# A change to a kernel

A Trainium2 kernel in raw Bass. Each change is traced through the code before it is run; then its result is given, and at the end why.

## The inputs

From the reference program:

~~~python
D_MODEL = 1024
BATCH = 1
SEQ = 256
DEPTH = 2
DEC_BATCH = 8
DEC_SEQ = 4
PAST_LEN = 1024
PAGE_SIZE = 128
HEAD_DIM = 64
ROT_DIM = HEAD_DIM // 4
ROPE_THETA = 500000.0
NORM_EPS = 1e-6
SCALE = HEAD_DIM ** -0.5
NEG_INF = -1e30
TINY = 1e-30
FORCE = 1e9
DIL_PATTERNS = ((128, 1), (512, 4), (2048, 16))
N_DIL = len(DIL_PATTERNS)
A_HEADS = 8
A_KV = 2
A_REP = A_HEADS // A_KV
A_WIDTH = A_HEADS * HEAD_DIM
A_QBLOCK = 128
B_WIDTH = D_MODEL // 2
CONV_W = 3
C_HEADS = 8
C_KV = 2
C_REP = C_HEADS // C_KV
C_WIDTH = C_HEADS * HEAD_DIM
CMP_LEN = 32
CMP_STRIDE = 16
CMP_HIDDEN = 2 * HEAD_DIM
SLC_BLOCK = 64
SLC_TOP = 16
WIN_C = 512
BAND = 128
C_QBLOCK = 64
N_NSA_ROWS = 4
N_BRANCH = 3
IN_NAMES = tuple(n for n, _ in IN_SPLITS)
IN_OFFSETS = tuple(int(v) for v in np.cumsum([w for _, w in IN_SPLITS])[:-1])
N_IN = sum(w for _, w in IN_SPLITS)
kernel_name = 'hybrid_dilated_conv_nsa_decoder_step'
~~~

The reference program's inputs, by name, type and shape:

~~~text
x_prompt: float32 [1, 256, 1024]
x_sample: float32 [8, 4, 1024]
cache_dil1_kv: float32 [2, 8, 128, 2, 2, 64]
cache_dil4_kv: float32 [2, 8, 512, 2, 2, 64]
cache_dil16_kv: float32 [2, 8, 1024, 2, 2, 64]
cache_win_kv: float32 [2, 8, 512, 2, 2, 64]
state_conv: float32 [2, 8, 2, 512]
cache_nsa_kv: float32 [2, 80, 128, 4, 2, 64]
page_table: int32 [8, 8]
norm_g: float32 [2, 1024]
w_in: float32 [2, 1024, 9752]
conv_w: float32 [2, 3, 512]
cmp_pe_k: float32 [2, 32, 64]
cmp_pe_v: float32 [2, 32, 64]
cmp_wk1: float32 [2, 2048, 128]
cmp_wk2: float32 [2, 128, 64]
cmp_wv1: float32 [2, 2048, 128]
cmp_wv2: float32 [2, 128, 64]
w_up_a: float32 [2, 512, 1024]
w_up_b: float32 [2, 512, 1024]
w_up_c: float32 [2, 512, 1024]
w_out: float32 [2, 1024, 1024]
final_norm_g: float32 [1024]
~~~

## The kernel

This version passes the check below. Parts that the changes do not touch are left out, as marked.

~~~python
import concourse.bass as bass
from concourse import mybir
import collections
import itertools
import numpy as np
FP32 = mybir.dt.float32
BF16 = mybir.dt.bfloat16
I32 = mybir.dt.int32
R32 = mybir.dt.float32r
ALU = mybir.AluOpType
ACT = mybir.ActivationFunctionType
AX = mybir.AxisListType
P = 128
D_MODEL = 1024
KT = D_MODEL // P
DEPTH = 2
SEQ = 256
REQ = 8
NEW = 4
NS = REQ * NEW
T = SEQ + NS
PROMPT_STORES = 3
POOL_PAGES = 15
POOL_PAGES_FIRST = 8
NEW_STORES = 3
PAST = 1024
PAGE = 128
PAGES = PAST // PAGE
HD = 64
HALF_ROT = 8
THETA = 500000.0
KV = 2
REP = 4
HEADS = KV * REP
EPS = 1e-6
NEG = -1e30
SCALE = HD ** -0.5
WIDTH = 512
WT = WIDTH // P
CMP_LEN, CMP_STRIDE, SLC = 32, 16, 64
NCP = (SEQ - CMP_LEN) // CMP_STRIDE + 1
NROW = (SEQ // 2 + 16) // 8
POS_ROW = SEQ // 2 // 8
NCS = (PAST - CMP_LEN) // CMP_STRIDE + 1
NBLK = PAST // SLC
NPH = (REQ * PAGES * 5) // 4
D1, D4, D16, WIN = 128, 512, 1024, 512
K16 = D16 // 16 * NEW
HB = 2
RB = REQ // HB
PARTS = (P, P, NS)
TOK0 = (0, P, 2 * P)
G_TOK = 7
KEYED = ("d1", "d4", "d16", "win", "slc")
NK = len(KEYED)
VW = NK * P
VCOL = {n: P * i for i, n in enumerate(KEYED)}
A_TYPES = ("d1", "d4", "d16")
FILLS_BANK = (("A", 0, REP - 1), ("A", 1, REP - 1), ("C", 1, REP - 1))
TILES = [("k", t) for t in KEYED] + [("cmp", 0), ("cmp", 1)] + [("q", t, r) for t in range(4) for r in range(REP)] + \
        [("v", t) for t in KEYED]
V_SLC = TILES.index(("v", "slc"))
V_FIRST, K_SLC = TILES.index(("v", "d1")), TILES.index(("k", "slc"))
RAW_AFTER = {("q", 2, 0): ("k", 0, 1), ("q", 3, 0): ("q", 0, 1), ("v", "d1"): ("q", 1, 1), ("v", "slc"): ("k", 1, 0)}
ROPE_AT = {4: ("k", 0, 0), 5: ("k", 1, 0), 7: ("k", 0, 1)} | {9 + 4 * t + 2 * h: ("q", t, h) for t in range(4) for h in range(2)}
NORM_AT = {10 + 2 * i: i for i in range(KT)}
MIX = P + K16 + 3 * NS
S_MIX, S_WIN = D4, D4 + MIX
S_WNEW = S_WIN + WIN
S_SNEW = S_WNEW + NS
S_SLC = S_SNEW + NS
S_CMP = S_SLC + PAST
S_ALL = S_CMP + 64
MASK_COLS = dict(a=3 * 256, c=256, cmp0=256, cmp1=256, sd4=D4, smix0=MIX, smix1=MIX, swin=WIN,
                 smisc0=P, smisc1=P)
def mask_at():
    at, out = 0, {}
    for name, n in MASK_COLS.items():
        out[name] = (at, at + n)
        at += n
    return out, at
class Now:
    layer = 0
def of_layer(key, layer):
    return (Now.layer if layer is None else layer, key)
class Signal:
    def __init__(self, nc, name, keys, by=1):
        self.sem, self.by, self.name = nc.alloc_semaphore(name), by, name
        self.place = {k: i + 1 for i, k in enumerate(keys)}
        assert len(self.place) == len(keys), name
        self.raised = 0
    def inc(self, key, layer=None):
        self.raised += 1
        assert self.place[of_layer(key, layer)] == self.raised, (self.name, key)
        return self.sem, self.by
    def at(self, key, layer=None):
        return self.sem, self.by * self.place[of_layer(key, layer)]
class Ring:
    def __init__(self, nc, name, keys, n, by=1, parts=lambda key: 1, free=True, first=0, given=(), restart=False,
                 slots=None):
        self.n, self.by, self.keys = n, by, list(keys)
        assert len(set(self.keys)) == len(self.keys), name
        self.full = [nc.alloc_semaphore(f"{name}{b}_full") for b in range(n)]
        self.free = [nc.alloc_semaphore(f"{name}{b}_free") for b in range(n)] if free else None
# ... lines 105 to 115 left out
    def buf(self, key, layer=None):
        return self.slot[of_layer(key, layer)]
    def fill(self, key, layer=None):
        return self.full[self.buf(key, layer)], self.by
    def is_full(self, key, layer=None):
        return self.full[self.buf(key, layer)], self.by * self.fills[of_layer(key, layer)]
    def release(self, key):
        k = of_layer(key, None)
        assert k not in self.released, k
        self.released.add(k)
        return self.free[self.slot[k]], 1
    def is_free(self, key):
        return self.free[self.buf(key)], self.nth[of_layer(key, None)] - 1
    def is_used(self, key, layer=None):
        return self.free[self.buf(key, layer)], self.nth[of_layer(key, layer)]
    def before(self, key):
        return self.last[of_layer(key, None)]
def wait(eng, sem_value):
    if sem_value[1] > 0:
        eng.wait_ge(*sem_value)
def prompt_units():
    return [(br, qt, r) for br in "AC" for qt in range(2) for r in range(REP)]
FEATS = [("za", kt) for kt in range(WT)] + [("zc", kt) for kt in range(WT)] + \
        [(kind, kt) for kt in range(WT) for kind in ("h", "c", "b", "zb")]
def unit_types(u):
    br, qt, _ = u
    if br == "C":
        return [("slc", "win")]
    return [A_TYPES] if qt == 0 else [A_TYPES[0:2], A_TYPES[2:3]]
def unit_chunks(u):
    return [(t, kb) for types in unit_types(u) for t in types for kb in range(u[1] + 1)]
def unit_turns(u):
    pieces = [(i, g) for i in range(len(unit_chunks(u))) for g in range(KV)]
    return [pieces[j:j + 4] for j in range(0, len(pieces), 4)]
def turns_in(u, part):
    n = len(unit_turns(u))
    return range(min(n, 2)) if part == 0 else range(2, n)
def steps(layer):
    out = []
    def splits(item, *quarters):
        return [(kind, item, q) for q in quarters for kind in ("round", "split")]
    def of_tile(kind, n):
        return (kind, ("tok", n // 4) if n < len(TILES) else ("feat", 0), n % 4)
    def tile_splits(*places):
        return [of_tile(kind, n) for n in places for kind in ("round", "split")]
    for i in range(len(TILES)):
        out.append(("proj", i))
        if i == 0:
            out += [of_tile("split", 2), of_tile("round", 3)]
            if layer == 0:
                out += [("square", 3), of_tile("split", 3)] + [("square", z) for z in range(4, KT)]
            else:
                out += [of_tile("split", 3), ("root",), ("rots",)]
        elif i < 4:
            out += tile_splits(*({1: (4,), 2: (5, 6), 3: (7,)}, {1: (4, 5), 2: (6,), 3: (7,)})[layer][i])
        else:
            out += tile_splits(i + 4)
        if (layer, i) == (0, 3):
            out += [("root",), ("rots",)]
        if i == (2 if layer else 5):
            out.append(("rnt",))
        for kind, z in (("nround", i - 1), ("nlow", i - 2), ("norm", i)):
            if z in NORM_AT:
                out.append((kind, NORM_AT[z]))
        if i in ROPE_AT:
            out.append(("rope",) + ROPE_AT[i])
        if i == TILES.index(("cmp", 1)):
            out.append(("pairs",))
    out += [("vturn", 1), ("vturn", 2), ("gc",), ("vturn", 3), ("vturn", 0)]
    units, feats, late = prompt_units(), list(FEATS), []
    def next_feat():
        n = len(FEATS) - len(feats)
        return [("feat",) + feats.pop(0)] + ([("pages", 0)] if n == 20 else [("pages", 1), ("pages", 2)] if n == 23 else [])
    coming = {kind: iter(range(4, len(FEATS))) for kind in ("round", "split")}
    def ahead(kind):
        return [(kind, ("feat", n // 4), n % 4) for n in itertools.islice(coming[kind], 1)]
    tail = lambda i: [("pturn", units[i], 1)] if i >= 0 and len(unit_turns(units[i])) > 2 else []
    pieces = [(hb, kind, bp, lh) for hb in range(HB) for kind in range(2) for bp in range(2) for lh in range(2)]
    begun = iter(pieces)
    begin = lambda: [(kind,) + z for z in itertools.islice(begun, 1) for kind in ("pround", "psplit")]
    w1_split = lambda kind, part: [("wround", kind, part), ("wsplit", kind, part)]
    blocks = {(0, 1): [("gates",)], (10, 0): [("ghid",)],
              (11, 0): [("ghidt",)], (12, 0): [("gkc",)], (13, 0): [("cscore", 0)], (14, 0): [("cturn", 0)],
              (10, 1): w1_split(0, 0), (11, 1): w1_split(0, 1),
              (14, 1): [("cpv", 0), ("gateC", 0)], (15, 0): [("cscore", 1)] + begin(), (15, 1): begin()}
    for i, u in enumerate(units):
        out.append(("score", u, 0))
        if i == 0:
            out.append(("gct",))
        second = (lambda kind: ahead(kind)) if i % 2 else (lambda kind: [])
        out += tail(i - 2) if u[0] == "C" else []
        out += ahead("round") + ahead("split")
        if len(unit_types(u)) == 2:
            out += next_feat() + tail(i - 2) + second("round") + [("score", u, 1)] + second("split") + late
        else:
            out += [("exp", u)] + next_feat() + (tail(i - 2) if u[0] == "A" else []) + second("round") + late + \
                [("scale", u)] + second("split")
        late = []
# ... lines 214 to 228 left out
    def piece():
        z = next(done)
        post = [("hpost",) + z[0:3]] if z[3] and z[0:3] != (1, 1, 1) else []
        return [("hid",) + z] + post + begin()
# ... lines 233 to 242 left out
           [("vc", 0), ("spv", 0, "win"), ("sturn", 1, "d4")] + piece() + \
           [("spv", 1, "d4"), ("sturn", 1, "mix"), ("imp", 0)] + piece() + \
           [("impsum", 0), ("spv", 1, "mix"), ("sturn", 1, "anew")] + piece() + \
           [("spv", 1, "anew"), ("soA", 1)] + piece() + [("kc", 1)] + piece() + \
           [("sgateA", 1), ("sscore", 1, "win")] + piece() + \
           [("sscore", 1, "cmp"), ("sexp", 1, "cmp"), ("sscore", 0, "slc0"), ("sscore", 0, "slc1"), ("sexp", 0, "slc")] + piece()
    out += [("cmpt", 1), ("sturn", 0, "cnew"), ("sscore", 1, "new"), ("hpost", 1, 1, 1), ("sturn", 0, "slc0"), ("imp", 1),
            ("spv", 0, "cnew"), ("vc", 1)] + splits(("gate", 0, 0), 0) + \
           [("sturn", 0, "slc1"), ("sexp", 1, "win"), ("impsum", 1)] + \
           [("sscore", 1, "slc0"), ("sscore", 1, "slc1"), ("sturn", 1, "win"), ("sexp", 1, "slc")] + splits(("gate", 0, 0), 1) + \
           [("gate", 0, 0, 0), ("spv", 1, "win"), ("spv", 0, "slc0")] + splits(("gate", 0, 0), 2) + \
           [("gate", 0, 0, 1), ("spv", 0, "slc1"), ("sturn", 1, "cnew"), ("soC", 0)] + splits(("gate", 0, 0), 3) + \
           [("sturn", 1, "slc0"), ("spv", 1, "cnew"), ("gate", 0, 0, 2), ("sturn", 1, "slc1"), ("sgateC", 0),
            ("osplit", 0), ("spv", 1, "slc0")] + splits(("up", 0, 0), 0, 1) + \
           [("gate", 0, 0, 3), ("spv", 1, "slc1")] + splits(("up", 0, 0), 2, 3) + splits(("gate", 0, 1), 0) + \
# ... lines 258 to 276 left out
def start(layer, i):
    return [(layer, ("start", i))] + [(layer, ("square", i))] * (layer > 0)
def program_steps():
    halves = lambda layer, q: [(layer, (kind, ("tok", 0), q)) for kind in ("round", "split")]
    starts = [start(0, i) for i in range(KT)]
    out = sum(starts[0:4], []) + halves(0, 0) + sum(starts[4:], []) + [(0, ("square", 0))] + halves(0, 1)
    out += [(0, ("square", 1)), (0, ("square", 2)), (0, ("round", ("tok", 0), 2))]
    for layer in range(DEPTH):
        out += steps(layer)
        for i in range(KT):
            out += [(layer, ("down", i // 4, i % 4))] + start(layer + 1, i)[::-1 if layer + 1 == DEPTH else 1]
            if 2 <= i < 6:
                out += [(layer, (kind, ("down", 1), i - 2)) for kind in ("round", "split")]
            elif i == 6 and layer + 1 < DEPTH:
                out += halves(layer + 1, 0) + halves(layer + 1, 1)
            elif i == 7 and layer + 1 < DEPTH:
                out.append((layer + 1, ("round", ("tok", 0), 2)))
    return out + [(DEPTH, ("root",)), (DEPTH, ("spread",))] + [(DEPTH, ("y", i)) for i in range(KT // 2)]
def trunk_program(nc, a, o):
    ALL = program_steps()
    STEPS = [s for layer, s in ALL if layer == 0]
    LAYERS = range(DEPTH)
    UNITS = prompt_units()
    MASK, NMASK = mask_at()
    SBUF_BASE = -(-nc.sbuf_base // 32) * 32
    of = lambda *kinds: [s for s in STEPS if s[0] in kinds]
    all_of = lambda *kinds: [(layer, s) for layer, s in ALL if s[0] in kinds]
    layered = lambda keys: [(layer, k) for layer in LAYERS for k in keys]
    place, row_end = {}, [0]
    def sb(name, shape, dt=FP32):
        place[name] = row_end[0]
        n = int(np.prod(shape[1:])) * (2 if dt == BF16 else 4)
        row_end[0] += -(-n // 32) * 32
        return nc.alloc_sbuf_tensor_at(name, shape, dt, offset=SBUF_BASE + place[name])
    def rounded(name, shape, tail="_r"):
        return nc.alloc_sbuf_tensor_at(name + tail, shape, R32, offset=SBUF_BASE + place[name])
# ... lines 313 to 364 left out
    ROWS = NROW - 1
# ... lines 366 to 370 left out
    PT = sb("PT", [P, 2, 768])
# ... lines 372 to 412 left out
    def col(at, n=1):
        return small[:, at:at + n]
# ... lines 415 to 426 left out
    least, which, hitv, dropv = col(173), col(174), col(176, 16), col(192, 16)
    slcx = col(208, 3)
    sgt = sb("sgt", [P, HB, 3, HEADS])
    ps = [nc.alloc_psum_tensor(f"bank{i}", [P, 512], FP32) for i in range(8)]
    pj_keys = []
    tr_keys, sc_keys, o_keys, pt_keys = [], [], [], []
    for layer, s in ALL:
# ... lines 434 to 454 left out
    PJ = Ring(nc, "proj_bank", pj_keys, 2)
    TR = Ring(nc, "turn_bank", tr_keys, 2)
    SC = Ring(nc, "score_bank", sc_keys, 2)
    O = Ring(nc, "out_bank", o_keys, 2)
    PTR = Ring(nc, "probT", pt_keys, 3, free=False)
# ... lines 460 to 466 left out
    big_keys = [("tok", g) for g in range(G_TOK)] + [("feat", i) for i in range(6)]
    for hb in range(HB):
        big_keys += [("kA", hb), ("win", hb), ("vA", hb)]
    BIG = Ring(nc, "big", layered(big_keys), 3, by=16, free=False, first=2, given=[(0, ("tok", 0))], restart=True)
    gate_keys = [("gate", fh, i) for fh in range(2) for i in range(3)] + [("down", nh) for nh in range(2)]
    up_keys = [("up", fh, i) for fh in range(2) for i in range(3)]
    GW = Ring(nc, "gate_weights", layered(gate_keys), 2, by=16, free=False, restart=True)
    UW = Ring(nc, "up_weights", layered(up_keys), 2, by=16, free=False, restart=True)
    loads = big_keys[0:-3] + [("kA", 1), ("vA", 1), ("win", 1), gate_keys[0]] + up_keys[0:2] + gate_keys[1:2]
    for gk, uk in zip(gate_keys[2:], up_keys[2:]):
        loads += [gk, uk]
    loads += gate_keys[-2:]
    assert sorted(loads) == sorted(big_keys + gate_keys + up_keys)
    def ring_of(k):
        return GW if k in gate_keys else UW if k in up_keys else BIG
    plain = big
    def bigb(k, big=big):
        if k in up_keys:
            return big[2][:, 2048 * UW.buf(k):2048 * (UW.buf(k) + 1)]
        if k == gate_keys[0]:
            return (paged if big is plain else paged_r)[1][:, :]
        return big[ring_of(k).buf(k)][:, :]
    def low(k):
        return bigb(k, big_r)
    def halves_of(k):
        return {(2, UW.buf(k, 0))} if k in up_keys else set() if k == gate_keys[0] else {(ring_of(k).buf(k, 0), h) for h in range(2)}
    def place_used_by(layer, k):
        sooner = [(z, j) for z in range(layer + 1) for j in (loads if z < layer else loads[0:loads.index(k)])]
        latest = {half: [z for z in sooner if half in halves_of(z[1])][-1:] for half in halves_of(k)}
        return sorted({z[0] for z in latest.values() if z}, key=sooner.index)
    split_keys = [k for k in big_keys if k[0] in ("tok", "feat")]
    def high_buf(k):
        return (gate_keys if k in gate_keys else split_keys).index(k) % 2
    def high(k):
        if k in up_keys:
            return kvp_r[:, 1 - UW.buf(k), :]
        return paged_r[high_buf(k)][:, :]
    FIRST_GATE = [qTC_high[:, :], kvp_r[:, 1, 0:1024], kvp_r[:, 0, 0:1024], kvp_r[:, 0, 1024:2048]]
    def high_part(k, q):
        return FIRST_GATE[q] if k == gate_keys[0] else split_part(high(k), k, q)
    def split_part(z, k, q):
        n = z.shape[1] // 4
        return z[:, n * q:n * (q + 1)]
    def high_used_by(layer, k):
        for keys in (gate_keys, up_keys, split_keys):
            if k in keys and keys.index(k) >= 2:
                return layer, keys[keys.index(k) - 2]
        if k in split_keys and layer:
            return layer - 1, gate_keys[-2 + high_buf(k)]
        return None
# ... lines 517 to 519 left out
    PAGE_PLACES = [paged[0], paged[1], big[0], long]
    PAGE_SLOTS = {("cmp", 0, 0): 1, ("cmp", 1, 0): 0, ("cmp", 0, 1): 1, ("cmp", 1, 1): 0, ("slc", 0, 1): 2,
                  ("slc", 0, 0): 1, ("slc", 1, 0): 0, ("slc", 1, 1): 3}
    HALF = RB * PAGES // 2
    def page_share(key, z):
        n = POOL_PAGES_FIRST if key[0:3] == ("cmp", 0, 0) else POOL_PAGES
        return [i for i in range(HALF * key[3], HALF * (key[3] + 1)) if (i % 2 == 0 and i < 2 * n) == (z == 0)]
    PG = [Ring(nc, f"pages_{who}", layered(page_keys), 8, by=16, parts=lambda key, z=z: len(page_share(key, z)),
               free=False, slots=lambda key: 2 * PAGE_SLOTS[key[0:3]] + key[3])
          for z, who in enumerate(("pool", "sp"))]
    def page_parts(piece):
        hb, kind, bp, lh = piece
        low = piece_rows(paged_r[PAGE_SLOTS[("cmp", kind, hb)]], piece)
        high = page_high[PIECES.index(piece) % 2].rearrange("p (m n) -> p m n", m=16)
        return [z.rearrange("p m (l n) -> p m l n", l=4) for z in (high, low)]
    def piece_rows(z, piece):
        _, _, bp, lh = piece
        rows = z[:, 2048 * bp:2048 * (bp + 1)].rearrange("p (m n) -> p m n", m=16)
        return rows[:, :, 64 * lh:64 * (lh + 1)]
    def piece_high(piece):
        return page_high[PIECES.index(piece) % 2].rearrange("p (m n) -> p m n", m=16)
    def pgb(key):
        return PAGE_PLACES[PAGE_SLOTS[key[0:3]]][:, :].rearrange("p (b g n) -> p b g n", b=RB, g=PAGES)
# ... lines 543 to 556 left out
    ROPED = [s[1:] for s in of("rope")]
# ... lines 558 to 567 left out
    HIDDEN = [s[0:4] for s in of("ghidt", "hid") if s[0] == "ghidt" or s[4] == 1]
    PIECES = [s[1:] for s in of("hid")]
    half_done = sig("half_of_hidden_done", [z for z in PIECES if z[3] == 0])
    pages_rounded, pages_split = sig("pages_rounded", PIECES), sig("pages_split", PIECES)
    w1_rounded, w1_split = (sig(n, [s[1:] for s in of("wround")]) for n in ("w1_rounded", "w1_split"))
# ... lines 573 to 585 left out
    dchain = nc.alloc_semaphore("dve_link")
    stored, stored_new = nc.alloc_semaphore("prompt_stored"), nc.alloc_semaphore("new_stored")
    copied = nc.alloc_semaphore("caches_copied")
    x_in = [nc.alloc_semaphore(f"x{i}_in") for i in range(KT // 2)]
    first_in = [nc.alloc_semaphore(f"first_weights{q}_in") for q in range(4)]
    g_in, const_in, late_in = [nc.alloc_semaphore(n) for n in ("norm_g_in", "constants_in", "late_constants_in")]
    x_kept = nc.dram_tensor("x_kept", [P, KT, T], FP32).ap()
    x_stored, x_back = nc.alloc_semaphore("x_stored"), nc.alloc_semaphore("x_back")
    set_up, y_ready, y_out = [nc.alloc_semaphore(n) for n in ("set_up", "y_ready", "y_out")]
    tanhs = [s for s in STEPS if s[0] == "gate" or (s[0] == "feat" and s[1][0] == "z")]
    tanh_slot = {s: i % 4 for i, s in enumerate(tanhs)}
    def tanh_free(s):
        i = tanhs.index(s)
        if i < 4:
            return None
        before = tanhs[i - 4]
        return PJ.is_used(before if before[0] == "feat" else ("up",) + before[1:])
    def pt_full(key):
        return TR.is_used(key + (len(unit_turns(key[1])) - 1,) if key[0] == "pturn" else key)
    def unit_used(u):
        return O.is_full(("o",) + u[0:2]) if u in FILLS_BANK else pv_done.at(("pv", u))
    def pt_used(layer, key):
        if key[2] == "slc1":
            return O.is_full(("o", "s", key[1]), layer)
        return pv_done.at(("spv",) + key[1:], layer)
    def pt_free(key):
        before = PTR.before(key)
        return pt_used(*before) if before else (None, 0)
    def big_used(layer, key):
        kind = key[0]
# ... lines 616 to 626 left out
    def pages_used(layer, key):
        kind, which, hb, h = key
        if kind == "cmp":
            return PJ.is_full(("hid", hb, which, h), layer)
        return O.is_full(("o", "s", hb), layer) if which else SC.is_full(("sscore", hb, "slc1"), layer)
    SROWS = {"d4": (("A",), [(P * c, P) for c in range(4)]),
# ... lines 633 to 638 left out
    SOFT = {"A": (0, 0, S_WIN, "mix"), "cmp": (1, S_CMP, 64, "cmp"), "win": (2, S_WIN, WIN + NS, "new"),
            "slc": (3, S_SNEW, NS + PAST, "slc1")}
    def conv_window(y):
        return y[:, SEQ + 2:SEQ + 2 + 6 * REQ].rearrange("p (b t) -> p b t", t=6)
    CONSTS = [(rot_c[:, :], a["rot_c"]), (rot_s[:, :], a["rot_s"]), (ident[:, :], a["ident"])]
    LATE = [(page_no[:, :], a["page_table"]), (identb[:, :], a["identb"]), (masks[:, :], a["masks"]),
# ... lines 645 to 647 left out
    def page_numbers(queue, z):
        queue.wait_ge(late_in, 16 * len(LATE))
        return [{i: queue.value_load(page_no[0:1, hb * RB * PAGES + i:hb * RB * PAGES + i + 1], min_val=0,
                                     max_val=NPH - 1) for h in range(2) for i in page_share(("cmp", 1 - z, hb, h), z)}
                for hb in range(HB)]
    def load_pages(queue, key, z, numbers):
        kind, which, hb, h = key
        if kind == "cmp" and hb == 0:
            queue.wait_ge(*big_used(Now.layer, split_keys[which - 2]))
        elif key[0:3] == ("slc", 0, 1):
            queue.wait_ge(*big_used(Now.layer, ("kA", 1)))
        elif key[0:3] == ("slc", 1, 1):
            queue.wait_ge(*PJ.is_full(("hid", 1, h, 1)))
        else:
            queue.wait_ge(*pages_used(*PG[z].before(key)))
        for i in page_share(key, z):
            b, g = divmod(i, PAGES)
            src = a["pool"][Now.layer, bass.ds(numbers[hb][i], 1), :, which + 2 * (kind == "slc"), :]
            queue.dma_start(pgb(key)[:, b, g, :], src.rearrange("a p n -> (a p) n")).then_inc(*PG[z].fill(key))
    with nc.Block() as block:
        @block.sync
        def _(sp):
            Now.layer = 0
            def load_x(i):
                sp.dma_start(x[:, 2 * i:2 * i + 2, :], a["x"][:, 2 * i:2 * i + 2, :]).then_inc(x_in[i], 16)
            def load_first(q):
                sp.dma_start(split_part(bigb(("tok", 0)), ("tok", 0), q), split_part(a["w_tok"][0, 0], ("tok", 0), q))\
                    .then_inc(first_in[q], 16)
            load_x(0)
            load_x(1)
            load_first(0)
            sp.wait_ge(x_in[0], 16)
            load_x(2)
            load_x(3)
            for q in range(1, 4):
                load_first(q)
            for dst, src in CONSTS:
                sp.dma_start(dst, src).then_inc(const_in, 16)
            for layer in LAYERS:
                Now.layer = layer
                n_copies = 0
                copies = [(n, b) for n in ("dil1", "dil4", "dil16", "win") for b in range(REQ)]
                def copy_cache(name, b):
                    old, new = a["cache_" + name], o["kept_" + name]
                    n = old.shape[2]
                    src = old[layer, b, NEW:n, :].rearrange("n c -> (n c)").rearrange("(s e) -> s e", s=16)
                    dst = new[layer, b, 0:n - NEW, :].rearrange("n c -> (n c)").rearrange("(s e) -> s e", s=16)
                    sp.dma_start(dst, src).then_inc(copied, 16)
                for key in loads:
                    if (layer, key) == (0, ("feat", 0)):
                        numbers = page_numbers(sp, 1)
                    at_key = {("vA", 0): both("cmp", 0, 0), ("kA", 1): both("cmp", 1, 0), ("vA", 1): both("cmp", 0, 1),
                              ("win", 1): both("cmp", 1, 1),
                              ("gate", 0, 0): both("slc", 0, 1) + both("slc", 0, 0) + [("slc", 1, 1, 0)],
                              ("up", 0, 0): both("slc", 1, 0) + [("slc", 1, 1, 1)]}
                    for page_key in at_key.get(key, []):
                        load_pages(sp, page_key, 1, numbers)
                    if key == ("gate", 0, 0):
                        sp.wait_ge(*pages_used(layer, ("slc", 0, 0, 1)))
                    elif key == ("gate", 0, 2):
                        sp.wait_ge(*pages_used(layer, ("slc", 0, 1, 1)))
                    elif key == ("gate", 1, 0):
                        sp.wait_ge(*PJ.is_full(("hid", 1, 0, 1)))
                        sp.dma_start(x[:, :, :], a["x"] if layer == 0 else x_kept).then_inc(x_back, 16)
                    for user in place_used_by(layer, key):
                        sp.wait_ge(*big_used(*user))
                    if (layer, key) == (0, ("tok", 0)):
                        continue
# ... lines 716 to 730 left out
                    elif kind == "gate":
                        dst, src = buf[:, :], a["w_gate"][layer, key[1], key[2]]
                    elif kind == "up":
                        dst, src = buf, a["w_up"][layer, key[1], key[2]]
                    else:
                        dst, src = buf[:, :], a["w_out"][layer, key[1]]
                    sp.dma_start(dst, src).then_inc(*ring_of(key).fill(key))
                    if kind == "tok":
                        while layer_loads:
                            sp.dma_start(*layer_loads.pop(0)).then_inc(layer_in.sem, 16)
                    if key == ("feat", 5):
                        sp.wait_ge(*SC.is_full(("score", ("A", 1, REP - 1), 1, KV - 1)))
                        sp.dma_start(long[:, :], a["w1"][layer]).then_inc(*w1_in.inc("all"))
                    if n_copies < len(copies) and key not in (("tok", 0), ("tok", 1)):
                        for _ in range(3 if kind == "feat" else 2):
# ... lines 746 to 749 left out
            for i in range(KT // 2):
                sp.wait_ge(y_ready, i + 1)
                sp.dma_start(o["y"][:, 2 * i:2 * i + 2, :], xnT[:, 2 * i:2 * i + 2, :]).then_inc(y_out, 16)
            sp.wait_ge(copied, 16 * DEPTH * len(copies))
            sp.wait_ge(y_out, 16 * (KT // 2))
        @block.gpsimd
        def _(pool):
            pool.wait_ge(*BIG.is_full(("tok", 1), 0))
            for dst, src in LATE:
                pool.dma_start(dst, src).then_inc(late_in, 16)
            numbers = page_numbers(pool, 0)
            def store(dst, src, done=stored_new):
                pool.dma_start(dst, src).then_inc(done, 16)
                return 1
            n_stores, n_new = 0, 0
            for layer, s in ALL:
                Now.layer = layer
                k = s[0]
                if (layer, s) == (1, ("root",)):
                    pool.wait_ge(*PJ.is_used(("down", 1, 3), 0))
                    pool.dma_start(x_kept, x[:, :, :]).then_inc(x_stored, 16)
                elif s == ("rope", "k", 0, 1):
# ... lines 772 to 802 left out
        def _(pe):
            mm = nc.tensor.matmul
            def precise(out, lhs, rhs, n, weights, quarter, ready=None):
                pe.wait_ge(*split_done.at(("split", weights, quarter)))
                for c in range(n):
                    if ready:
                        pe.wait_ge(*ready(c))
                    (lh, ll), (rh, rl) = lhs(c), rhs(c)
                    for i, (l, r) in enumerate(((lh, rh), (lh, rl), (ll, rh))):
                        last = mm(out, l, r, start=(c == 0 and i == 0), stop=(c == n - 1 and i == 2))
                return last
            def parts_of(key, q4):
                n = WT if key in up_keys else KT
                return [z.rearrange("p (k n) -> p k n", k=n) for z in (high_part(key, q4), split_part(low(key), key, q4))]
            def transposes(key, parts):
                wait(pe, TR.is_free(key))
                for i, (out, in_) in enumerate(parts):
                    n = in_.shape[0]
                    last = nc.tensor.transpose(out, in_, ident[0:n, 0:n])
                last.then_inc(*TR.fill(key))
            for layer, s in ALL:
# ... lines 824 to 1041 left out
                    def q(t, b=None):
                        return qblk[:, t, hb, :] if b is None else qblk[:, t, hb, 32 * b:32 * (b + 1)]
                    def mask(name, cols):
                        m0 = MASK[name][0]
                        mm(bank[:, 0:cols], identb[:, :], masks[:, m0:m0 + cols], start=True, stop=False,
                           skip_group_check=True)
                    def add(out, qs, ks):
                        return mm(out, qs, ks, start=False, stop=True, skip_group_check=True)
# ... lines 1050 to 1168 left out
                elif k == "up":
# ... lines 1170 to 1173 left out
                    precise(pj(s)[:, 0:T], lambda c: (wh[:, c, :], wl[:, c, :]),
                            lambda c: (oT_high[i][:, c, :], oT_low[i][:, c, :]), WT, ("up", fh, i), q4)\
                        .then_inc(*PJ.fill(s))
                elif k == "down":
                    _, nh, q4 = s
                    wait(pe, PJ.is_free(s))
                    wh, wl = parts_of(("down", nh), q4)
                    precise(pj(s)[:, 0:T], lambda c: (wh[:, c, :], wl[:, c, :]),
                            lambda c: (m_high[c], m_low[c]), KT, ("down", nh), q4,
                            lambda c: merged.at((c // 4, 2, c % 4))).then_inc(*PJ.fill(s))
        @block.scalar
        def _(act):
# ... lines 1186 to 1188 left out
            for layer, s in ALL:
                Now.layer = layer
                k = s[0]
                if k == "start":
# ... lines 1193 to 1199 left out
                    else:
                        act.wait_ge(*PJ.is_used(("down", i // 4, i % 4), layer - 1))
                    f(xg_high[:, i, :] if layer < DEPTH else xg[:, i, :], x[:, i, :], ACT.Identity,
                      scale=gT[:, layer, i:i + 1]).then_inc(*x_rounded.inc(s))
                elif k == "square":
                    i = s[1]
                    if layer == DEPTH:
                        act.wait_ge(*PJ.is_used(("down", i // 4, i % 4), layer - 1))
                    if i >= 2:
                        act.wait_ge(*summed.at(("square", max(i - 2, 1))))
                    f(squared_x[i % 2][:, 0:T], x[:, i, :], ACT.Square).then_inc(*squared.inc(s))
                elif k == "root":
                    act.wait_ge(*TR.is_full(s))
                    dst, src = (rnB, tr(s)[:, 0:T]) if layer < DEPTH else (rn, tr(s)[:, 0:3])
                    f(dst, src, ACT.Sqrt, bias=eps, scale=1.0 / D_MODEL).then_inc(*TR.release(s))
                elif k == "rnt":
                    act.wait_ge(*TR.is_full(s))
# ... lines 1217 to 1221 left out
                elif k == "proj" and TILES[s[1]][0] != "cmp":
# ... lines 1223 to 1227 left out
                    dst = raw_q[TILES[i][1]][:, TILES[i][2], :] if kind == "q" else raw_k[i // K_SLC][:, i % K_SLC, :] \
                        if kind == "k" else prod[:, :] if i == V_SLC else raw_v[:, i - V_FIRST, :]
                    f(dst, pj(s)[:, 0:T], ACT.Copy, scale=SCALE if kind == "q" else 1.0).then_inc(*PJ.release(s))
                elif k == "vturn":
                    act.wait_ge(*TR.is_full(s))
# ... lines 1233 to 1240 left out
                        f(v_prompt[:, j - 1, 0:512] if j < 3 else v_new[:, 0:512], tr(s)[0:PARTS[j - 1], :], ACT.Identity,
                          scale=rn[0:PARTS[j - 1], j - 1:j]).then_inc(*TR.release(s))
                elif k == "round":
                    item, q = s[1:]
                    if (layer, item) == (0, ("tok", 0)):
                        act.wait_ge(first_in[q], 16)
                    else:
                        act.wait_ge(*ring_of(item).is_full(item))
                    if high_used_by(layer, item):
                        act.wait_ge(*big_used(*high_used_by(layer, item)))
                    if item == ("gate", 0, 0):
                        act.wait_ge(*(PJ.is_full(("hid", 1, 1, 1)), PJ.is_full(("hid", 1, 1, 1)),
                                      PJ.is_full(("vc", 1)), hid_done.at(("hid", 1, 1, 1)))[q])
                    elif item == ("gate", 0, 1):
                        act.wait_ge(*PJ.is_full(("gate", 0, 0, 3)))
                    elif item == ("up", 0, 0):
                        act.wait_ge(*(PJ.is_full(("gate", 0, 0, 1)) if q < 2 else pv_done.at(("spv", 1, "cnew"))))
                        if q == 2:
                            act.wait_ge(stored_new, 16 * NEW_STORES * (layer + 1))
                    elif item == ("up", 0, 1):
                        act.wait_ge(*PJ.is_full(("gate", 0, 0, 3)))
                    f(high_part(item, q), split_part(bigb(item), item, q), ACT.Copy)\
                        .then_inc(*high_done.inc(s))
# ... lines 1264 to 1401 left out
        def _(dve):
# ... lines 1403 to 1409 left out
            def link(ins):
                n_link[0] += 1
                ins.then_inc(dchain, 1)
                dve.wait_ge(dchain, n_link[0])
            def split(high, low, full):
                link(v.tensor_copy(high, full))
                return v.tensor_tensor(low, full, high.bitcast(FP32), ALU.subtract)
            SWAP = [i ^ HALF_ROT if i < 2 * HALF_ROT else i for i in range(32)]
            def turn_pairs(part, turned):
                n = part.shape[1]
                cos, sin = (rot_n[:, z, :].unsqueeze(1).to_broadcast([P, n, T]) for z in range(2))
                link(v.stream_shuffle(turned, part, SWAP))
                v.tensor_tensor(turned, turned, sin, ALU.mult)
                link(v.tensor_tensor(part, part, cos, ALU.mult))
                return part, turned
            a_mask, c_mask = [masks[:, MASK[z][0]:MASK[z][1]].rearrange("p (t n) -> p t n", n=256) for z in "ac"]
            def masked_max(out, scores, mask, nk, top):
                out, scores = (z.rearrange("p (t n) -> p t n", n=nk) for z in (out, scores))
                return v.tensor_tensor_reduce(out, scores, mask, 1.0, -3e38, ALU.add, ALU.max, top)
            for layer, s in ALL:
# ... lines 1430 to 1654 left out
                elif k == "wsplit":
# ... lines 1656 to 1658 left out
                    v.tensor_tensor(w1_low[:, at:at + 1024], long[:, at:at + 1024], W1_HIGH[kind][part].bitcast(FP32),
                                    ALU.subtract).then_inc(*w1_split.inc(s[1:]))
                elif k == "psplit":
                    hb, kind = s[1:3]
# ... lines 1663 to 1666 left out
                elif k == "hpost":
# ... lines 1668 to 1680 left out
                    dve.wait_ge(*hid_tanh.at(key))
                    if hb:
                        dve.wait_ge(*PJ.is_full(("vc" if kind else "kc", 0)))
                    by_g = lambda z: z.rearrange("p (g n) -> p g n", g=KV)
                    v.scalar_tensor_tensor(by_g(hid[kind])[:, :, P * bp:P * (bp + 1)], by_g(hidt), 1.0, by_g(hidp),
                                           ALU.add, ALU.mult).then_inc(*hid_done.inc(key))
                elif k in ("gkc", "kc"):
                    who = "p" if k == "gkc" else s[1]
                    dve.wait_ge(*PJ.is_used(s))
                    dve.wait_ge(*(roped.at(("q", 3, 1)) if who == "p" else kc_done.at("p" if who == 0 else 0)))
                    n = NCP if k == "gkc" else 256
                    part, turned = kcr[:, 0:n], kct[:, 0:n]
                    by_block = lambda z: z.rearrange("p (b n) -> p b n", n=min(n, 64))
                    cos, sin = (z[:, 0:min(n, 64)].unsqueeze(1).to_broadcast([P, max(n // 64, 1), min(n, 64)])
                                for z in (blk_c, blk_s))
                    link(v.stream_shuffle(turned, part, SWAP))
                    v.tensor_tensor(by_block(turned), by_block(turned), sin, ALU.mult)
                    link(v.tensor_tensor(by_block(part), by_block(part), cos, ALU.mult))
                    if k == "gkc":
                        for g in range(KV):
                            rows = slice(HD * g, HD * (g + 1))
                            last = v.tensor_tensor(kcz[rows, g, 0:NCP], part[rows, :], turned[rows, :], ALU.add)
                    else:
                        last = v.tensor_tensor(kcT[s[1]], by_block(part), by_block(turned), ALU.add)
                    last.then_inc(*kc_done.inc(who))
                elif k == "gates":
                    dve.wait_ge(*PJ.is_full(s))
# ... lines 1708 to 1733 left out
                elif k == "sexp":
                    _, hb, what = s
                    i, c0, n, scores = SOFT[what]
                    dve.wait_ge(*SC.is_used(("sscore", hb, scores)))
                    if what == "slc":
                        dve.wait_ge(*SC.is_used(("sscore", hb, "new")))
                        dve.wait_ge(*SC.is_used(("sscore", hb, "slc0")))
                        link(v.tensor_reduce(slcx[:, 2:3], srow[:, S_SNEW:S_SNEW + NS], AX.X, ALU.max))
                        v.tensor_reduce(smx[:, i:i + 1], slcx, AX.X, ALU.max, negate=True).then_inc(*smaxed.inc((hb, what)))
# ... lines 1743 to 1840 left out
def constants():
# ... lines 1842 to 1845 left out
    def rot(pos):
        ang = pos.astype(f)[:, None] * inv[None, :]
        cos, sin = np.cos(ang).astype(f), np.sin(ang).astype(f)
        return np.concatenate([cos, cos], 1), np.concatenate([-sin, sin], 1)
# ... lines 1850 to 1864 left out
    key = rb * 1000 + rg * 100 + rt
# ... lines 1866 to 1882 left out
    for qt in range(2):
        ok = (CMP_STRIDE * n + CMP_LEN - 1 <= row[:, None] + P * qt) & (n < NCP)
        m["cmp%d" % qt] = np.tile(ok, (1, HEADS))
# ... lines 1886 to 1903 left out
SPLITS = dict(q_a=3 * WIDTH, k_a=384, v_a=384, z_a=WIDTH, h_b=WIDTH, b_b=WIDTH, c_b=WIDTH, z_b=WIDTH, q_c=WIDTH,
              kv_c=768, g_c=24, z_c=WIDTH, g_merge=3 * D_MODEL)
def tiles(w, n):
    d, kk, cols = w.shape
    m = min(n, P)
    return np.ascontiguousarray(w.reshape(d, kk // P, P, cols // n, n // m, m).transpose(0, 3, 2, 4, 1, 5)
                                .reshape(d, cols // n, P, kk // P * n))
def layouts(x_prompt, x_sample, cache_dil1_kv, cache_dil4_kv, cache_dil16_kv, cache_win_kv, state_conv, cache_nsa_kv,
            page_table, norm_g, w_in, conv_w, cmp_pe_k, cmp_pe_v, cmp_wk1, cmp_wk2, cmp_wv1, cmp_wv2, w_up_a, w_up_b,
            w_up_c, w_out, final_norm_g):
    A = {}
    D = DEPTH
# ... lines 1916 to 1921 left out
    def by_rep(w):
        return w.reshape(D, D_MODEL, KV, REP, HD).transpose(0, 1, 3, 2, 4).reshape(D, D_MODEL, WIDTH)
# ... lines 1924 to 1955 left out
    def keys(*ks):
        z = np.concatenate(ks, 2).reshape(D, HB, RB, -1, P)
        return z.transpose(0, 1, 4, 2, 3)
    def values(*vs):
        z = np.concatenate(vs, 2).reshape(D, HB, RB, -1, P, P)
        return z.transpose(0, 1, 4, 2, 3, 5).reshape(D, HB, P, RB, -1)
# ... lines 1962 to 1974 left out
OUTS = {"y": (P, KT, T), "conv_state_out": (DEPTH, P, WT, 2 + 2 * REQ), "keys_prompt": (DEPTH, P, NK, SEQ),
# ... lines 1976 to 1979 left out
def kernel(**inputs):
# ... lines 1981 to 1986 left out
    a = {k[3:]: nc.dram_tensor(k, v.shape, mybir.dt.from_np(v.dtype), kind="ExternalInput").ap()
         for k, v in arrays.items()}
    o = {k: nc.dram_tensor("out_" + k, shape, FP32, kind="ExternalOutput").ap() for k, shape in OUTS.items()}
# ... lines 1990 to 2000 left out
    def rows(*zs):
        z = np.stack(zs, 2)
        return z.reshape(DEPTH, z.shape[1], len(zs), KV, HD)
# ... lines 2004 to 2006 left out
        new = z[:, SEQ:].reshape(DEPTH, REQ, NEW, 2, KV, HD)
# ... lines 2008 to 2015 left out
~~~

## The check

Each version is built for the chip and then run in the instruction-level simulator with its race detector on. The run must end, and the outputs must be finite and agree with the reference within bounds. A version can fail by a data race, a semaphore race, a deadlock, NaN or inf, wrong values, a read of memory that it has not written, or a refusal by the build. The simulator fills memory that was never written with NaN and refuses most reads of bytes that still belong to an earlier tile.

## Change 1, to the kernel above

~~~diff
--- before.py
+++ after.py
@@ -169,13 +169,14 @@
         elif i < 4:
             out += tile_splits(*({1: (4,), 2: (5, 6), 3: (7,)}, {1: (4, 5), 2: (6,), 3: (7,)})[layer][i])
         else:
-            out += tile_splits(i + 4)
+            last_low = [("nlow", KT - 1)] if NORM_AT.get(i - 2) == KT - 1 else []
+            out += last_low + tile_splits(i + 4)
         if (layer, i) == (0, 3):
             out += [("root",), ("rots",)]
         if i == (2 if layer else 5):
             out.append(("rnt",))
         for kind, z in (("nround", i - 1), ("nlow", i - 2), ("norm", i)):
-            if z in NORM_AT:
+            if z in NORM_AT and (kind, NORM_AT[z]) not in out:
                 out.append((kind, NORM_AT[z]))
         if i in ROPE_AT:
             out.append(("rope",) + ROPE_AT[i])
@@ -196,7 +197,6 @@
     w1_split = lambda kind, part: [("wround", kind, part), ("wsplit", kind, part)]
     blocks = {(0, 1): [("gates",)], (10, 0): [("ghid",)],
               (11, 0): [("ghidt",)], (12, 0): [("gkc",)], (13, 0): [("cscore", 0)], (14, 0): [("cturn", 0)],
-              (10, 1): w1_split(0, 0), (11, 1): w1_split(0, 1),
               (14, 1): [("cpv", 0), ("gateC", 0)], (15, 0): [("cscore", 1)] + begin(), (15, 1): begin()}
     for i, u in enumerate(units):
         out.append(("score", u, 0))
@@ -204,7 +204,7 @@
             out.append(("gct",))
         second = (lambda kind: ahead(kind)) if i % 2 else (lambda kind: [])
         out += tail(i - 2) if u[0] == "C" else []
-        out += ahead("round") + ahead("split")
+        out += ahead("round") + ahead("split") + {12: w1_split(0, 0), 13: [("gkcr",)], 15: w1_split(0, 1)}.get(i, [])
         if len(unit_types(u)) == 2:
             out += next_feat() + tail(i - 2) + second("round") + [("score", u, 1)] + second("split") + late
         else:
@@ -246,9 +246,8 @@
            [("spv", 1, "anew"), ("soA", 1)] + piece() + [("kc", 1)] + piece() + \
            [("sgateA", 1), ("sscore", 1, "win")] + piece() + \
            [("sscore", 1, "cmp"), ("sexp", 1, "cmp"), ("sscore", 0, "slc0"), ("sscore", 0, "slc1"), ("sexp", 0, "slc")] + piece()
-    out += [("cmpt", 1), ("sturn", 0, "cnew"), ("sscore", 1, "new"), ("hpost", 1, 1, 1), ("sturn", 0, "slc0"), ("imp", 1),
-            ("spv", 0, "cnew"), ("vc", 1)] + splits(("gate", 0, 0), 0) + \
-           [("sturn", 0, "slc1"), ("sexp", 1, "win"), ("impsum", 1)] + \
+    out += [("cmpt", 1), ("sturn", 0, "cnew"), ("sscore", 1, "new"), ("hpost", 1, 1, 1), ("sturn", 0, "slc0"), ("sexp", 1, "win"),
+            ("imp", 1), ("spv", 0, "cnew"), ("vc", 1), ("sturn", 0, "slc1"), ("impsum", 1)] + splits(("gate", 0, 0), 0) + \
            [("sscore", 1, "slc0"), ("sscore", 1, "slc1"), ("sturn", 1, "win"), ("sexp", 1, "slc")] + splits(("gate", 0, 0), 1) + \
            [("gate", 0, 0, 0), ("spv", 1, "win"), ("spv", 0, "slc0")] + splits(("gate", 0, 0), 2) + \
            [("gate", 0, 0, 1), ("spv", 0, "slc1"), ("sturn", 1, "cnew"), ("soC", 0)] + splits(("gate", 0, 0), 3) + \
@@ -284,13 +283,11 @@
     for layer in range(DEPTH):
         out += steps(layer)
         for i in range(KT):
-            out += [(layer, ("down", i // 4, i % 4))] + start(layer + 1, i)[::-1 if layer + 1 == DEPTH else 1]
-            if 2 <= i < 6:
-                out += [(layer, (kind, ("down", 1), i - 2)) for kind in ("round", "split")]
-            elif i == 6 and layer + 1 < DEPTH:
-                out += halves(layer + 1, 0) + halves(layer + 1, 1)
-            elif i == 7 and layer + 1 < DEPTH:
-                out.append((layer + 1, ("round", ("tok", 0), 2)))
+            early = {i: [(layer, (kind, ("down", 1), i - 1)) for kind in ("round", "split")] for i in range(1, 5)}
+            if layer + 1 < DEPTH:
+                early |= {5: halves(layer + 1, 0), 6: halves(layer + 1, 1), 7: [(layer + 1, ("round", ("tok", 0), 2))]}
+            out += early.get(i, [])[0:1] + [(layer, ("down", i // 4, i % 4))]
+            out += start(layer + 1, i)[::-1 if layer + 1 == DEPTH else 1] + early.get(i, [])[1:2]
     return out + [(DEPTH, ("root",)), (DEPTH, ("spread",))] + [(DEPTH, ("y", i)) for i in range(KT // 2)]
 def trunk_program(nc, a, o):
     ALL = program_steps()
@@ -589,6 +586,7 @@
     x_in = [nc.alloc_semaphore(f"x{i}_in") for i in range(KT // 2)]
     first_in = [nc.alloc_semaphore(f"first_weights{q}_in") for q in range(4)]
     g_in, const_in, late_in = [nc.alloc_semaphore(n) for n in ("norm_g_in", "constants_in", "late_constants_in")]
+    FIRST, first_half_in = gate_keys[0], nc.alloc_semaphore("first_half_of_first_gate_in")
     x_kept = nc.dram_tensor("x_kept", [P, KT, T], FP32).ap()
     x_stored, x_back = nc.alloc_semaphore("x_stored"), nc.alloc_semaphore("x_back")
     set_up, y_ready, y_out = [nc.alloc_semaphore(n) for n in ("set_up", "y_ready", "y_out")]
@@ -702,6 +700,9 @@
                               ("up", 0, 0): both("slc", 1, 0) + [("slc", 1, 1, 1)]}
                     for page_key in at_key.get(key, []):
                         load_pages(sp, page_key, 1, numbers)
+                        if page_key == ("slc", 1, 0, 0):
+                            sp.dma_start(bigb(FIRST)[:, 2048:4096], a["w_gate"][layer, 0, 0][:, 2048:4096])\
+                                .then_inc(*GW.fill(FIRST))
                     if key == ("gate", 0, 0):
                         sp.wait_ge(*pages_used(layer, ("slc", 0, 0, 1)))
                     elif key == ("gate", 0, 2):
@@ -734,7 +735,10 @@
                         dst, src = buf, a["w_up"][layer, key[1], key[2]]
                     else:
                         dst, src = buf[:, :], a["w_out"][layer, key[1]]
-                    sp.dma_start(dst, src).then_inc(*ring_of(key).fill(key))
+                    if key == FIRST:
+                        sp.dma_start(dst[:, 0:2048], src[:, 0:2048]).then_inc(first_half_in, 16)
+                    else:
+                        sp.dma_start(dst, src).then_inc(*ring_of(key).fill(key))
                     if kind == "tok":
                         while layer_loads:
                             sp.dma_start(*layer_loads.pop(0)).then_inc(layer_in.sem, 16)
@@ -1244,6 +1248,8 @@
                     item, q = s[1:]
                     if (layer, item) == (0, ("tok", 0)):
                         act.wait_ge(first_in[q], 16)
+                    elif item == FIRST and q < 2:
+                        act.wait_ge(first_half_in, 16 * (layer + 1))
                     else:
                         act.wait_ge(*ring_of(item).is_full(item))
                     if high_used_by(layer, item):
@@ -1684,11 +1690,11 @@
                     by_g = lambda z: z.rearrange("p (g n) -> p g n", g=KV)
                     v.scalar_tensor_tensor(by_g(hid[kind])[:, :, P * bp:P * (bp + 1)], by_g(hidt), 1.0, by_g(hidp),
                                            ALU.add, ALU.mult).then_inc(*hid_done.inc(key))
-                elif k in ("gkc", "kc"):
-                    who = "p" if k == "gkc" else s[1]
-                    dve.wait_ge(*PJ.is_used(s))
+                elif k in ("gkcr", "kc"):
+                    who = "p" if k == "gkcr" else s[1]
+                    dve.wait_ge(*PJ.is_used(("gkc",) if who == "p" else s))
                     dve.wait_ge(*(roped.at(("q", 3, 1)) if who == "p" else kc_done.at("p" if who == 0 else 0)))
-                    n = NCP if k == "gkc" else 256
+                    n = NCP if k == "gkcr" else 256
                     part, turned = kcr[:, 0:n], kct[:, 0:n]
                     by_block = lambda z: z.rearrange("p (b n) -> p b n", n=min(n, 64))
                     cos, sin = (z[:, 0:min(n, 64)].unsqueeze(1).to_broadcast([P, max(n // 64, 1), min(n, 64)])
@@ -1696,7 +1702,7 @@
                     link(v.stream_shuffle(turned, part, SWAP))
                     v.tensor_tensor(by_block(turned), by_block(turned), sin, ALU.mult)
                     link(v.tensor_tensor(by_block(part), by_block(part), cos, ALU.mult))
-                    if k == "gkc":
+                    if k == "gkcr":
                         for g in range(KV):
                             rows = slice(HD * g, HD * (g + 1))
                             last = v.tensor_tensor(kcz[rows, g, 0:NCP], part[rows, :], turned[rows, :], ALU.add)
~~~

### Trace

1. Hunks in order.
- `steps`: the last `nlow` moves ahead of the tile splits at one trip, with a guard against a duplicate.
- `blocks`: the `w1_split(0, ...)` entries leave; they return at units 12 and 15, with a new step `gkcr` at 13.
- Tail of `steps`: `sexp 1 win` moves ahead of `imp 1`; the FIRST quarter 0 split moves after `impsum 1`.
- `program_steps`: rounds and splits of `("down", 1)` and of the next `tok 0` move one trip earlier.
- New semaphore `first_half_in` and name `FIRST`.
- SP: columns 2048:4096 of FIRST load after the `("slc", 1, 0, 0)` pages and raise `GW.fill(FIRST)`; columns 0:2048 load at the old place and raise `first_half_in`.
- ACT: `round` of FIRST with q<2 waits on `first_half_in`, else on the ring.
- DVE: the body of `gkc` moves to `gkcr`.

2. Moved `nlow`. `NORM_AT` is `10 + 2 * i`, so KT-1=7 sits at 24, and `NORM_AT.get(i - 2) == 7` holds at i=26. `TILES` has 5+2+16+5=28 entries, so trip 26 exists. The later loop at i=26 would add `("nlow", 7)` and finds it in `out`. It appears once, and `nround 7` came at i=25. This is only a shift of one place inside the trip.

3. `gkcr`. Does its wait name an existing key? It uses `PJ.is_used(("gkc",))`, and `gkc` remains at block (12, 0). `gkcr` enters in unit 13. `cscore 0` is at block (13, 0); its consumer waits and the emission place of blocks are left out. The key order of `kc_done` is also left out. No printed line contradicts p, 0, 1.

4. W1 splits. The signals take their keys from `of("wround")`, in step order: (0,0) then (0,1), as before. `W1_HIGH` and the kind 1 entries are left out. The pieces using them are in the part after the units, and `hid` follows unit 15. Printed lines show nothing wrong.

5. Down trips. i=1: round q0 of `("down", 1)`, then down(0,1), then split q0. i=4: round q3, down(1,0), split q3. down(1,0) on PE needs split q0, done at i=1; down(1,3) at i=7 needs q3 of i=4. The high buffer is `high_buf` of index 7, slot 1, guarded by `high_used_by` giving gate(1,2), whose steps lie before all down steps. At i=5, tok 0 of layer 1 takes slot 0, guarded by `("down", 0)`, whose last step is i=3. No cycle appears.

6. FIRST, bytes. `paged[1]` has RB*PAGES*128 = 4*8*128 = 4096 columns, and each quarter is 1024. q0 and q1 cover 0:2048, the part counted by `first_half_in` at 16*(layer+1). q2 and q3 cover 2048:4096. Is `paged[1]` free? `("slc", 0, 0)` lives there, and SP waits on `pages_used(layer, ("slc", 0, 0, 1))`, i.e. `SC.is_full(("sscore", 0, "slc1"))`, at key gate(0,0). The second half is issued at key up(0,0), later on the same sequencer, so the memory is safe.

7. Deadlock through the late half? Before it, SP waits for `PG.before(("slc", 1, 0, 0))`, the previous holder of slot 0, cmp 1 1 half 0, hence `hid 1 1 0` full. That PE step comes before `vc 1` and before any FIRST round. No cycle.

8. Semaphore for the late half. FIRST has index 0 in `gate_keys`, and GW has two slots, so FIRST and gate(0,2), index 2, share `full[0]`. Per layer, FIRST expects +16 and gate(0,2) the next +16. The wait for FIRST is now reached by ACT only at q=2. Question: can the gate(0,2) DMA be issued before ACT passes that wait?

9. SP order is FIRST, up(0,0), up(0,1), gate(0,1), gate(0,2). What holds gate(0,2)?
- `pages_used(layer, ("slc", 0, 1, 1))`, i.e. `sscore 1 slc1` full. That step is before split q1.
- `place_used_by`: `halves_of(FIRST)` is the empty set, so FIRST's own readers are never waited on. Slot 0 of BIG was last held by kA 1 (index 16, (2+16)%3=0).
- Earlier on SP, gate(0,1) waits for the user of win 1 (slot 1), and the up keys wait for vA 1 (slot 2). `big_used` is partly left out; the last win 1 step listed is `spv 1 win`.
- The `slc 1 1 1` pages wait for `hid 1 1 1`.
All these steps precede `splits(("gate", 0, 0), 2)`: the list reads `("gate", 0, 0, 0), ("spv", 1, "win"), ("spv", 0, "slc0")`, then q2.

10. Did the old code close this? There the q0 round waited on `GW.is_full(FIRST)`. PE's gate(0,0,0) waits for split q0, which follows that round, and `spv 1 win` follows gate(0,0,0) on PE. So ACT's observation of FIRST's 16 came before SP could issue gate(0,1) and then gate(0,2). Now q0 and q1 observe only `first_half_in`. The chain to `spv 1 win` carries no knowledge of the second half.

11. By numbers in layer 0: `full[0]`=0. SP has issued the late half, then after `spv 1 win` issues gate(0,1) and gate(0,2). ACT waits for 16 at q2. The +1 steps can come from either DMA. The Trainium skill's DMA page says completion is not FIFO per issuing engine and warns that two DMAs in flight sharing one semaphore can satisfy a wait before the first has fully landed. ACT could then round columns 2048:4096 before they land. In layer 1 the same happens with the next count.

12. Could another engine supply the order? Split q2 on DVE follows ACT's round; PE's gate(0,0,2) follows that split; nothing else waits on FIRST's ring fill. Lines 716 to 730 of SP are left out and could hold a wait, but the printed waits for gate(0,2) do not reach ACT's q2.

13. Moved `sexp 1 win`: its inputs, `sscore 1 win` and `sscore 1 new`, are already earlier in the list. It needs nothing from `imp 1` in the printed lines.

14. Weighing. The normalisation, down and sexp moves close; gkcr and the W1 moves rest partly on hidden lines. The open fault is the shared ring semaphore: the wait on FIRST's 16 can be met by gate(0,2)'s increments. The forecast is a semaphore race, found ahead of any wrong value; the remaining doubt is the unseen `big_used` and SP lines.

Verdict before the run: it fails with a semaphore race (chance of passing: 36 in 100).

### Result

The version failed with a semaphore race.

~~~text
SemaphoreRace: SP (I-1326) increments semaphore 122:gate_weights0_full from 16 to 32 and is not ordered after Activation (I-13126)'s wait for it >= 16, which can be met by SP (I-1225) (incremented it to 16) and also by this update: on hardware the wait may pass after either.
~~~

## Trying a fix

Steps 8 to 11 found it: SP I-1225, the late half, takes gate_weights0_full to 16; SP I-1326, likely gate(0,2), takes it to 32 unordered with Activation I-13126, the q2 wait. The half awaited at q0 must raise the ring semaphore; the late half needs its own.

~~~diff
--- before.py
+++ after.py
@@ -587,5 +587,5 @@
     first_in = [nc.alloc_semaphore(f"first_weights{q}_in") for q in range(4)]
     g_in, const_in, late_in = [nc.alloc_semaphore(n) for n in ("norm_g_in", "constants_in", "late_constants_in")]
-    FIRST, first_half_in = gate_keys[0], nc.alloc_semaphore("first_half_of_first_gate_in")
+    FIRST, late_half_in = gate_keys[0], nc.alloc_semaphore("late_half_of_first_gate_in")
     x_kept = nc.dram_tensor("x_kept", [P, KT, T], FP32).ap()
     x_stored, x_back = nc.alloc_semaphore("x_stored"), nc.alloc_semaphore("x_back")
@@ -703,5 +703,5 @@
                         if page_key == ("slc", 1, 0, 0):
                             sp.dma_start(bigb(FIRST)[:, 2048:4096], a["w_gate"][layer, 0, 0][:, 2048:4096])\
-                                .then_inc(*GW.fill(FIRST))
+                                .then_inc(late_half_in, 16)
                     if key == ("gate", 0, 0):
                         sp.wait_ge(*pages_used(layer, ("slc", 0, 0, 1)))
@@ -737,5 +737,5 @@
                         dst, src = buf[:, :], a["w_out"][layer, key[1]]
                     if key == FIRST:
-                        sp.dma_start(dst[:, 0:2048], src[:, 0:2048]).then_inc(first_half_in, 16)
+                        sp.dma_start(dst[:, 0:2048], src[:, 0:2048]).then_inc(*GW.fill(FIRST))
                     else:
                         sp.dma_start(dst, src).then_inc(*ring_of(key).fill(key))
@@ -1249,6 +1249,6 @@
                     if (layer, item) == (0, ("tok", 0)):
                         act.wait_ge(first_in[q], 16)
-                    elif item == FIRST and q < 2:
-                        act.wait_ge(first_half_in, 16 * (layer + 1))
+                    elif item == FIRST and q >= 2:
+                        act.wait_ge(late_half_in, 16 * (layer + 1))
                     else:
                         act.wait_ge(*ring_of(item).is_full(item))
~~~

The q0 round now observes the ring count before split q0, gate(0,0,0) and spv 1 win, so gate(0,2) should again follow it. The q1 wait is covered through q0. The late semaphore gets one increment of 16 per layer, with the layer 0 wait long before the layer 1 load. The semaphore count and both transfers stay as they were. A second fault in the moved gkcr, W1 or down steps may still show, since parts of their code are left out. Chance of passing: 77 in 100.

The patched version passed the check.

The run confirms that the race is gone and that no second fault stops the check; the patched version was not run on a chip. The patch cures the fault and gives up neither the split load nor its later wait. "The half awaited at q0 must raise the ring semaphore" is too strong: a semaphore of its own would also do, were FIRST left out of the ring's count. That `spv 1 win` holds the next loads back is likely, since part of `big_used` is left out.

## Why change 1 failed

The Trainium skill's DMA page gives the rule: two DMAs in flight on one semaphore can meet a wait before the first has landed. Before the change the q0 round waited on `GW.is_full(FIRST)`, and split q0, `("gate", 0, 0, 0)` and, likely, SP's wait for `("spv", 1, "win")` came after it. After the change q0 and q1 wait on `first_half_in`, and ACT first waits for the ring count at q2. Nothing orders the increment by the `("gate", 0, 2)` load after that wait, or after the late half's increments that it counts. A chip could therefore have rounded unlanded columns 2048:4096 in the failing version (not run).

The trace in hindsight. The forecast was right. Steps 8 to 11 decided it and hold. Recounted and holding: gate indices 0 and 2, `(2+16)%3=0` for `kA 1`, 4096 columns, 28 tiles.

Step 1 is false in part: "and of the next `tok 0` move one trip earlier". Only quarter 0 goes from trip 6 to 5; quarter 1 stays at 6 and the round of quarter 2 at 7, though both rounds now stand before that trip's `down`. Step 2 calls the move of `nlow` a shift of one place, but in the step list it passes two steps, the `round` and the `split` of `tile_splits(30)`. The forecast rests on neither.

Steps 3, 4, 9 and 12 leaned on left-out lines. The first result settles those of 9 and 12: no hidden wait ordered the pair. The patched version keeps the moved `gkcr`, W1, `nlow`, `down` and `sexp` steps and passes, so none of them hid a second fault that the check finds.

To carry over. When a change splits a load or moves its first wait later, look for the next DMA that raises the same ring semaphore and ask whether the old, earlier wait was what held that DMA back. If so, order that DMA's increment anew, after the moved wait or after the increments that the moved wait counts, or give the part that is awaited late a semaphore of its own.
